# A change to a kernel

A Trainium2 kernel in Tile. Each change is traced through the code before it is run; then its result is given, and at the end why.

## The inputs

From the reference program:

~~~python
D_MODEL = 1024
BATCH = 1
SEQ = 128
DEPTH = 1
DEC_BATCH = 1
DEC_SEQ = 1024
PAST_LEN = 128
GRID_W = 64
HEAD_DIM = 64
WIDTH_A = D_MODEL // 2
N_HEADS_A = WIDTH_A // HEAD_DIM
WIN_R = 8
WIN_C = 16
WIDTH_B = D_MODEL // 4
N_GROUPS_B = 4
GROUP_B = WIDTH_B // N_GROUPS_B
WIDTH_C = D_MODEL // 4
POOL_WINDOWS = (2, 4, 8, 16)
GROUP_C = WIDTH_C // len(POOL_WINDOWS)
Q_BLOCK = 128
EPS = 1e-6
NEG_INF = -1e30
BASE_W = 4 * WIDTH_A + 2 * WIDTH_B + 2 * WIDTH_C
IN_WIDTH = BASE_W + 3 * D_MODEL
SPLIT_POINTS = (WIDTH_A, 2 * WIDTH_A, 3 * WIDTH_A, 4 * WIDTH_A,
                4 * WIDTH_A + WIDTH_B, 4 * WIDTH_A + 2 * WIDTH_B,
                4 * WIDTH_A + 2 * WIDTH_B + WIDTH_C, BASE_W,
                BASE_W + D_MODEL, BASE_W + 2 * D_MODEL)
kernel_name = 'hybrid_natten_fnet_pool_diffusion_step'
_drawn_inputs = setup_inputs
def setup_inputs(seed: int = 0) -> dict:
    key = jax.random.key(seed)
    ks = jax.random.split(key, 20)
    def nrm(k, shape, s):
        return jax.random.normal(k, shape, jnp.float32) * s
    return {
        'x_prompt': nrm(ks[0], (BATCH, SEQ, D_MODEL), 1.0),
        'x_sample': nrm(ks[1], (DEC_BATCH, DEC_SEQ, D_MODEL), 1.0),
        'cache_k': nrm(ks[2], (DEC_BATCH, DEPTH, N_HEADS_A, PAST_LEN, HEAD_DIM), 1.0),
        'cache_v': nrm(ks[3], (DEC_BATCH, DEPTH, N_HEADS_A, PAST_LEN, HEAD_DIM), 1.0),
        'c': nrm(ks[4], (DEC_BATCH, D_MODEL), 1.0),
        'c_ctx': nrm(ks[5], (D_MODEL,), 1.0),
        'norm_g': 1.0 + nrm(ks[6], (DEPTH, D_MODEL), 0.02),
        'w_ada': nrm(ks[7], (DEPTH, D_MODEL, 3 * D_MODEL), 0.5 * D_MODEL ** -0.5),
        'b_ada': nrm(ks[8], (DEPTH, 3 * D_MODEL), 0.01),
        'w_in': nrm(ks[9], (DEPTH, D_MODEL, IN_WIDTH), D_MODEL ** -0.5),
        'q_norm_g': 1.0 + nrm(ks[10], (DEPTH, HEAD_DIM), 0.02),
        'k_norm_g': 1.0 + nrm(ks[11], (DEPTH, HEAD_DIM), 0.02),
        'rpb': nrm(ks[12], (DEPTH, N_HEADS_A, 2 * WIN_R - 1, 2 * WIN_C - 1), 0.1),
        'w_fnet': nrm(ks[13], (DEPTH, WIDTH_B, WIDTH_B), WIDTH_B ** -0.5),
        'w_pool': nrm(ks[14], (DEPTH, len(POOL_WINDOWS), GROUP_C, GROUP_C), GROUP_C ** -0.5),
        'pool_scale': 1.0 + nrm(ks[15], (DEPTH, WIDTH_C), 0.02),
        'p_a': nrm(ks[16], (DEPTH, WIDTH_A, D_MODEL), WIDTH_A ** -0.5),
        'p_b': nrm(ks[17], (DEPTH, WIDTH_B, D_MODEL), WIDTH_B ** -0.5),
        'p_c': nrm(ks[18], (DEPTH, WIDTH_C, D_MODEL), WIDTH_C ** -0.5),
        'w_o': nrm(ks[19], (DEPTH, D_MODEL, D_MODEL), D_MODEL ** -0.5),
    }
def setup_inputs(seed=0):
    import zlib
    import numpy as np
    out = dict(_drawn_inputs(seed))
    spreads = {}
    factors = {'cache_k': 8.0,
     'cache_v': 7.521,
     'norm_g': 2.832,
     'b_ada': 4.419,
     'q_norm_g': 8.0,
     'k_norm_g': 2.739,
     'rpb': 8.0,
     'pool_scale': 8.0}
    for name, (base, spread) in spreads.items():
        noise = np.random.default_rng([zlib.crc32(name.encode()), seed]).standard_normal(out[name].shape)
        drawn = base * np.exp(spread * noise) if base else spread * noise
        out[name] = __import__('jax').numpy.asarray(drawn.astype(out[name].dtype))
    for name, factor in factors.items():
        out[name] = (out[name] * factor).astype(out[name].dtype)
    return out
~~~

## The kernel

This version passes the check below. Parts that the changes do not touch are left out, as marked.

~~~python
from contextlib import ExitStack
import ml_dtypes
import numpy as np
import concourse.bass as bass
import concourse.tile as tile
from concourse import mybir
from concourse.masks import make_identity
from concourse._compat import with_exitstack
F32 = mybir.dt.float32
F32R = mybir.dt.float32r
F16 = mybir.dt.float16
BF16 = mybir.dt.bfloat16
# ... lines 13 to 15 left out
AX = mybir.AxisListType
P = 128
D = 1024
KT = 8
NS = 1024
NT = 1152
CH = 384
EPS = 1e-6
KC0 = (0, 8, 24, 32)
CTYPE = (0, 1, 1, 2)
# ... lines 26 to 33 left out
def mixer_layer(ctx: ExitStack, tc: tile.TileContext, xs, xp, smalls, qgrow, kgrow, bgate, wss, wgate, w1, w3, pw, wo,
                kctx, vctx, rpbp, wfnet, wpool, masks, dftch, dce, dco, dso, dse, dpr, poolw, pooledge,
                y_prompt, y_sample, new_k, new_v):
    nc = tc.nc
    V, S, G, T = nc.vector, nc.scalar, nc.gpsimd, nc.tensor
    pers = ctx.enter_context(tc.tile_pool(name="pers", bufs=1))
# ... lines 40 to 50 stand in the diff
        hi = olp.tile([P, 512], F32R, tag="oh", name=f"oh_{name}", bufs=3)
        lo = olp.tile([P, 512], F32R, tag="ol", name=f"ol_{name}", bufs=3)
        V.tensor_copy(hi[:, :n], raw[:, :n])
        V.tensor_tensor(lo[:, :n], raw[:, :n], hi[:, :n].bitcast(F32), op=ALU.subtract)
        return hi, lo
# ... lines 56 to 74 stand in the diff
        V.tensor_tensor(sc_[:, 1:2], sc_[:, 0:1], shs, op=ALU.mult)
        V.reciprocal(sc_[:, 1:2], sc_[:, 1:2])
    def split16(hi, lo, raw, sc_):
        S.activation(hi, raw, AF.Copy, scale=sc_[:, 0:1])
        V.scalar_tensor_tensor(lo, raw, sc_[:, 0:1], hi, op0=ALU.mult, op1=ALU.subtract)
    def prep(pieces, name):
        unit = {"w": []}
        raws = []
        for i, src in enumerate(pieces):
            n = src.shape[-1]
            raw = wp.tile([P, WU], F32, tag="wr", name=f"wr_{name}{i}", bufs=NR)
# ... lines 86 to 96 stand in the diff
        for i, raw in enumerate(raws):
            n = raw.shape[-1]
            hi = wp.tile([P, WU], F16, tag="wh", name=f"wh_{name}{i}", bufs=8)
            lo = wp.tile([P, WU], F16, tag="wl", name=f"wl_{name}{i}", bufs=8)
# ... lines 101 to 107 left out
    def run(g, n=99):
        r = None
        for _ in range(n):
            x = next(g, None)
            if x is None:
                break
            r = x
        return r
    def mm3(out, lh, ll, rh, rl, first, last):
        T.matmul(out, lh, rh, start=first, stop=False)
        T.matmul(out, lh, rl, start=False, stop=False)
        T.matmul(out, ll, rh, start=False, stop=last)
    ident = pers.tile([P, P], F32, name="ident")
# ... lines 121 to 125 left out
    onesp = pers.tile([P, P], F32, name="onesp")
# ... lines 127 to 131 left out
    mhalf = pers.tile([P, 4], F32, name="mhalf")
    G.memset(mhalf, -0.5)
    col = pers.tile([P, 44], F32, name="col")
    sil = pers.tile([P, KT, 32], F32, name="sil")
# ... lines 136 to 141 left out
    ks_ = pers.tile([P, 8], F32, name="ks_")
    kb_ = pers.tile([P, 8], F32, name="kb_")
    with tc.tile_pool(name="hp", bufs=1, side="right") as hp:
        hh, hl = [], []
        for i in range(2):
            hh.append(hp.tile([P, 4, NT], F16, name=f"hh{i}"))
            hl.append(hp.tile([P, 4, NT], F16, name=f"hl{i}"))
# ... lines 149 to 156 left out
        munits = {}
        def m_load(i):
            if i < len(MORDER):
                munits[i] = prep_m(MORDER[i], f"m{i}")
                run(munits[i], 1)
        def m_ahead(i, c):
            if c == -1 and i + 2 < 9:
                m_load(i + 2)
            if c == -1 and i == 8:
                m_load(10)
            if c == -1 and i > 8:
# ... lines 168 to 174 stand in the diff
        def m_chunk(pt, wus, c):
            for k in range(KT):
                m_step(pt, wus, c, k)
        with tc.tile_pool(name="qkv", bufs=1) as qkv:
            def p1_mm(pt, t, wu, k, first, last):
                a = slice(t * P, (t + 1) * P)
                hi, lo = wu["w"][k // 2]
                b = slice((k % 2) * CH, (k % 2) * CH + CH)
                mm3(pt[:, :CH], hk(hh, k, a), hk(hl, k, a), hi[:, b], lo[:, b], first, last)
            def new_pair(p, wu):
                inv = wu["inv"]
                g = qkv.tile([P, 4, 64], F32, tag="grow", name=f"grow{p}", bufs=1)
                gs4 = qkv.tile([P, 4], F32, tag="gs4", name=f"gs4{p}", bufs=2)
                for i, (row, sc_) in enumerate(((qgb, qs_), (kgb, ks_))):
                    V.tensor_scalar(gs4[:, 2 * i:2 * i + 2], sc_[:, 2 * p:2 * p + 2], inv, None, op0=ALU.mult)
                    V.tensor_tensor(g[:, 2 * i:2 * i + 2], row.unsqueeze(1).to_broadcast([P, 2, 64]),
                                    gs4[:, 2 * i:2 * i + 2].unsqueeze(2).to_broadcast([P, 2, 64]), op=ALU.mult)
                f = qkv.tile([P, 4], F32, tag="vf", name=f"vf{p}", bufs=3)
                i8, sv, un, scv = (f[:, i:i + 1] for i in range(4))
# ... lines 194 to 197 left out
                V.reciprocal(un, sv)
                V.tensor_tensor(un, un, inv, op=ALU.mult)
                V.reciprocal(scv, un)
# ... lines 201 to 250 stand in the diff
                nc.sync.dma_start(qgb, qgrow.to_broadcast([P, 64]))
                nc.sync.dma_start(kgb, kgrow.to_broadcast([P, 64]))
                wa = {}
                xt = {}
                def load_wa(i):
                    w = st.tile([P, 2, 512], F32, tag="wa", name=f"wa{i}", bufs=NWA)
                    nc.sync.dma_start(w, wss[i // 4][:, 2 * (i % 4):2 * (i % 4) + 2])
                    wa[i] = w
# ... lines 259 to 264 stand in the diff
                ex = st.tile([P, 16], F32, name="ex")
# ... lines 266 to 300 stand in the diff
                    if j == 0:
                        pas[b] = bank("p1", f"pa{b}")
                    pa = pas[b]
                    for q in range(2):
# ... lines 305 to 313 stand in the diff
                    pbv = pb[:, :8].rearrange("p (j c) -> p j c", c=2)
                    kk = slice(2 * b, 2 * b + 2)
                    bsh = col[:, 24 + 2 * b:26 + 2 * b].unsqueeze(2).to_broadcast([P, 2, 2])
                    bsc = col[:, 32 + 2 * b:34 + 2 * b].unsqueeze(2).to_broadcast([P, 2, 2])
                    ng = col[:, 16 + 2 * b:18 + 2 * b].unsqueeze(2).to_broadcast([P, 2, 2])
                    V.tensor_tensor(sh[:, kk, :], pbv[:, 0:2], bsh, op=ALU.add)
                    V.tensor_tensor(gs[:, kk, :], pbv[:, 2:4], bsc, op=ALU.add)
                    V.tensor_scalar(gs[:, kk, :], gs[:, kk, :], 1.0, None, op0=ALU.add)
                    V.tensor_tensor(gs[:, kk, :], gs[:, kk, :], ng, op=ALU.mult)
# ... lines 323 to 345 left out
                def h_full(k, eng):
                    for a, c in ((slice(0, NS), 1), (slice(NS, NT), 0)):
                        if eng is S:
                            S.activation(xT[:, k, a], xT[:, k, a], AF.Identity, bias=sh[:, k, c:c + 1], scale=gs[:, k, c:c + 1])
                        else:
                            V.tensor_scalar(xT[:, k, a], xT[:, k, a], gs[:, k, c:c + 1], sh[:, k, c:c + 1], op0=ALU.mult, op1=ALU.add)
                def make_h(k):
                    a = slice(0, NT)
                    S.activation(hk(hh, k, a), xT[:, k], AF.Copy, scale=shs)
                    V.scalar_tensor_tensor(hk(hl, k, a), xT[:, k], shs, hk(hh, k, a), op0=ALU.mult, op1=ALU.subtract)
                def v_scales(vall):
                    vm = st.tile([P, 4], F32, name="vm")
                    V.tensor_reduce(vm, vall, axis=AX.X, op=ALU.max, apply_absolute_value=True)
                    pv = bank("po", "pvm")
# ... lines 360 to 369 left out
                def head_scales(kall):
# ... lines 371 to 381 left out
                    V.tensor_scalar(kd, ident[:8, :8], gm[:, 0:1], None, op0=ALU.mult)
                    pks = bank("po", "pks")
                    T.matmul(pks[:, :8], ones8, kd, start=True, stop=True)
# ... lines 385 to 451 stand in the diff
                    src = bass.AP(tensor=rpbp.tensor, offset=(2 * p + hd) * 23 * 63,
                                  ap=[[63, 8], [1, 16], [1, 993]])
                    nc.sync.dma_start(g[:, :993], src)
                    c["gt"][hd] = g
                def pair_loads(c):
                    p = c["p"]
                    kr = at.tile([P, 2, P], F32, tag="kr", name=f"kr{p}", bufs=1)
                    nc.sync.dma_start(kr, kctx[p])
                    vr = at.tile([P, 3, 2, 64], F32, tag="vr", name=f"vr{p}", bufs=1)
                    nc.sync.dma_start(vr, vctx[p].rearrange("p (r h d) -> p r h d", r=3, h=2))
                    ka = at.tile([P, 2, 1280], F16, tag="ka", name=f"ka{p}", bufs=2)
# ... lines 463 to 490 stand in the diff
                            T.transpose(ov, t_cols(toks[4 * g + j], hd), id16)
                    z = at.tile([P, 2, 512], F16, tag="q", name=f"q{p}_{g}", bufs=4)
                    S.copy(z.rearrange("p a b -> p (a b)"), pq.rearrange("p a b -> p (a b)"))
# ... lines 494 to 497 left out
                def group_k(c, g):
                    p, toks = c["p"], c["toks"]
                    pk = bank("po", f"pk{p}_{g}", (P, 2, 512), F16)
# ... lines 501 to 511 left out
                def setup_prompt(c):
                    p, toks = c["p"], c["toks"]
                    pq = bank("po", f"pqp{p}", (P, 4, P), F16)
                    for i in range(4):
                        T.transpose(pq[:, i], t_cols(toks[8], i), id16)
                    z = at.tile([P, 4, P], F16, tag="pq", name=f"pqz{p}", bufs=2)
# ... lines 518 to 528 left out
                def bias_tile(c, p, hd, rb, ct):
                    key = (hd, rb, ct)
                    if key not in c["bias"]:
                        b = at.tile([P, 16, 32], F32, tag="bias", name=f"bias{p}_{hd}_{rb}_{ct}", bufs=3)
# ... lines 533 to 536 left out
                        c0 = GC0[ct]
# ... lines 538 to 546 left out
                def stage_a(it):
                    p, hd, rb, cb = it["p"], it["hd"], it["rb"], it["cb"]
# ... lines 549 to 552 left out
                    if rb == 2:
                        z, zb = c["pq"]
                        T.matmul(pS[:, :P], z[:, hd], z[:, 2 + hd], start=True, stop=False)
                        T.matmul(pS[:, :P], z[:, hd], zb[:, hd], start=False, stop=True)
# ... lines 557 to 563 stand in the diff
                        T.matmul(pS, c["q"][rb][:, hd, bs],
                                 kx[:, hd].rearrange("p (r c) -> p r c", c=64)[:, r0:r0 + 16, KC0[cb]:KC0[cb] + 32],
                                 start=(i == 0), stop=(i == 1))
# ... lines 567 to 572 left out
                def stage_b(it):
                    tag, n = it["tag"], it["n"]
                    e = it["sn"] if n == 512 else at.tile([P, 512], F32, tag="sn", name=f"e{tag}", bufs=3)
                    sm_ = at.tile([P, 1], F32, tag="sm", name=f"sm{tag}", bufs=3)
                    S.activation(e[:, :n], it["sn"], AF.Exp, bias=it["mn"], scale=-1.0, accum_out=sm_)
                    ri = at.tile([P, 1], F32, tag="ri", name=f"ri{tag}", bufs=4)
                    V.reciprocal(ri, sm_)
# ... lines 580 to 592 stand in the diff
                    key = (rb, cb)
                    if key not in c["yt"]:
                        c["yt"][key] = at.tile([P, P], F32, tag="yt", name=f"yt{p}_{rb}_{cb}", bufs=6)
                    yt = c["yt"][key]
                    po = bank("po", f"po{tag}")
                    nk = n // P
                    pairs = ((0, 0), (0, 1), (1, 0))
# ... lines 600 to 605 left out
                def stage_e(it):
                    c = it["c"]
                    p, hd, rb, cb = it["p"], it["hd"], it["rb"], it["cb"]
# ... lines 609 to 618 left out
                def u_tiles():
                    for i in range(4):
                        for c in range(3):
# ... lines 622 to 633 stand in the diff
                ORDER = [(0, 2, 0), (1, 2, 0), (0, 0, 0), (0, 1, 0), (1, 0, 0), (1, 1, 0),
                         (0, 0, 1), (0, 0, 2), (0, 1, 1), (0, 1, 2), (1, 0, 1), (1, 0, 2), (1, 1, 1), (1, 1, 2),
                         (0, 0, 3), (0, 1, 3), (1, 0, 3), (1, 1, 3)]
                NI = len(ORDER)
# ... lines 638 to 643 stand in the diff
                    nextw["g"] = prep_pair(p) if p < 4 else prep_m(MORDER[0], "m0")
                    run(nextw["g"], 1)
                def next_step():
# ... lines 647 to 649 left out
                def chain():
                    for p in range(5):
                        ev = {}
                        def at_(n, f, *a):
                            ev.setdefault(n, []).append((f, a))
# ... lines 655 to 693 stand in the diff
                            yield
                ch = chain()
# ... lines 696 to 707 stand in the diff
                        it = items[it]
                        if (j + 2) % NI == NI - 1 and it["p"] < 3:
                            load_bias(pairs[it["p"] + 1], 1)
                        it["c"] = pairs[it["p"]]
# ... lines 712 to 729 stand in the diff
        with ExitStack() as bctx:
            th, tl = [None] * 4, [None] * 4
# ... lines 732 to 743 left out
            with ExitStack() as cctx:
# ... lines 745 to 861 left out
                HALVES = dict(oe=(2, 256, dse, 256), ee=(3, 0, dce, 258), oo=(2, 256, dso, 256), eo=(2, 0, dco, 256))
# ... lines 863 to 882 left out
                def over_channels(name, fh, fl):
                    nl, w0 = HALVES[name][:2]
# ... lines 885 to 985 left out
            with tc.tile_pool(name="gp", bufs=1, **TW) as gp:
# ... lines 987 to 1039 left out
        w2 = w2ctx.enter_context(tc.tile_pool(name="w2", bufs=1, side="right", **TW))
# ... lines 1041 to 1059 left out
        HN = NT // 2
# ... lines 1061 to 1066 left out
        with tc.tile_pool(name="ta", bufs=1, side="right", **TW) as tp:
# ... lines 1068 to 1091 left out
            with tc.tile_pool(name="tt", bufs=1, **TW) as tt:
                def combos(k, q):
                    def f(z):
                        return z
# ... lines 1096 to 1132 left out
        gx = ctx.enter_context(tc.tile_pool(name="gx", bufs=1, **TW))
# ... lines 1134 to 1252 left out
    with tc.tile_pool(name="fo", bufs=1, side="right", **TW) as fo:
# ... lines 1254 to 1256 left out
        def m_load(m):
            parts = []
            if m < 6:
                src = gx.tile([P, HN + 64], F32, tag="mr", name=f"mr{m}", bufs=2)
                nc.sync.dma_start(src, m_d[m][:, 512:NT])
                m_split(m, 1, src, slice(0, HN + 64), slice(0, HN + 64))
            else:
                m_split(m, 1, last_m[m - 6, 0], slice(512, HN), slice(0, HN - 512))
                m_split(m, 1, last_m[m - 6, 1], slice(0, HN), slice(HN - 512, NT - 512))
# ... lines 1266 to 1294 left out
    for rb in range(2):
        for ct, cb in ((0, 0), (1, 1), (2, 3)):
# ... lines 1297 to 1324 left out
    pw_ = np.zeros((P, 2), f8)
# ... lines 1326 to 1334 left out
    return dict(masks=mask.reshape(P, -1).astype(ml_dtypes.bfloat16), dftch=dch.reshape(P, -1).astype(f), dce=dce.astype(f),
                dco=dco.astype(f), dso=dso.astype(f), dse=dse.astype(f), dpr=dpr.astype(f), poolw=pw_.astype(f),
                pooledge=pe.reshape(P, -1).astype(f))
# ... lines 1338 to 1361 left out
    vc = a["cache_v"][0, 0].reshape(4, 2, 4, 32, 64)
# ... lines 1363 to 1374 left out
def kernel(**inputs):
# ... lines 1376 to 1383 left out
    for name in _INS:
        a = _np.ascontiguousarray(laid[name])
        arrays[f"in_{name}_dram"] = a
        args.append(nc.dram_tensor(f"in_{name}_dram", a.shape, _mybir.dt.from_np(a.dtype), kind="ExternalInput").ap())
    for i, (shape, dtype) in enumerate(_OUTS):
        dt = _mybir.dt.from_np(_np.dtype(dtype))
        args.append(nc.dram_tensor(f"out_{i}_dram", shape, dt, kind="ExternalOutput").ap())
# ... lines 1391 to 1393 left out
    yp, ys, nk, nv = (r.results[0][f"out_{i}_dram"] for i in range(4))
    return (yp.reshape(1, 128, 1024), ys.reshape(1, 1024, 1024), nk.reshape(1, 1, 8, 128, 64), nv.reshape(1, 1, 8, 128, 64))
~~~

## The check

Each version is built for the chip and then run in the instruction-level simulator with its race detector on. The run must end, and the outputs must be finite and agree with the reference within bounds. A version can fail by a data race, a semaphore race, a deadlock, NaN or inf, wrong values, a read of memory that it has not written, or a refusal by the build. The simulator fills memory that was never written with NaN and refuses most reads of bytes that still belong to an earlier tile. Tile gives a tile its slot at its first write; tiles of one tag take their slots in the order in which the code first writes them, while other ready work may be reordered; a deadlock over slots is found when the kernel is built.

## Change 1, to the kernel above

~~~diff
--- before.py
+++ after.py
@@ -40,11 +40,17 @@
     wctx = ctx.enter_context(ExitStack())
     wp = wctx.enter_context(tc.tile_pool(name="wp", bufs=1))
     pctx = ctx.enter_context(ExitStack())
-    ps = pctx.enter_context(tc.tile_pool(name="ps", bufs=1, space=bass.MemoryType.PSUM))
     dr = ctx.enter_context(tc.tile_pool(name="dr", bufs=1, space=bass.MemoryType.DRAM))
-    BANKS = {"p1": 2, "s": 2, "pt": 2, "po": 2}
+    BANKS = {}
+    psum = {}
+    def banks(name, **counts):
+        pctx.close()
+        psum["pool"] = pctx.enter_context(tc.tile_pool(name=name, bufs=1, space=bass.MemoryType.PSUM, reuse_waits="tile"))
+        BANKS.clear()
+        BANKS.update(counts)
+    banks("psa", p1=3, s=2, pt=1, po=2)
     def bank(tag, name, shape=(P, 512), dt=F32):
-        return ps.tile(list(shape), dt, tag=tag, name=name, bufs=BANKS[tag])
+        return psum["pool"].tile(list(shape), dt, tag=tag, name=name, bufs=BANKS[tag])
     def load_unit(src, n, name):
         raw = wp.tile([P, WU], F32, tag="wr", name=f"or_{name}", bufs=NR)
         nc.sync.dma_start(raw[:, :n], src)
@@ -56,19 +62,23 @@
     def squares(pool, raws, name):
         ss = pool.tile([P, len(raws)], F32, tag="wss", name=f"wss_{name}", bufs=3)
         for i, r in enumerate(raws):
-            n = r.shape[-1]
-            jk = pool.tile([P, 1024], BF16, tag="wjk", name=f"wjk_{name}{i}", bufs=1)
-            S.activation(jk[:, :n], r, AF.Square, scale=1.0 / 16384, accum_out=ss[:, i:i + 1])
+            square(pool, ss, r, i, name)
         return ss
+    def square(pool, ss, r, i, name):
+        n = r.shape[-1]
+        jk = pool.tile([P, 1024], BF16, tag="wjk", name=f"wjk_{name}{i}", bufs=1)
+        S.activation(jk[:, :n], r, AF.Square, scale=1.0 / 16384, accum_out=ss[:, i:i + 1])
     def pow2(x):
         V.tensor_scalar(x.bitcast(I32), x.bitcast(I32), 0x7F800000, None, op0=ALU.bitwise_and)
-    def scale_of(pool, ss, pk, name):
-        n = ss.shape[-1]
-        T.matmul(pk, onesp, ss, start=True, stop=True)
+    def scale_root(pool, pk, name):
         sc_ = pool.tile([P, 3], F32, tag="wsc", name=f"wsc_{name}", bufs=6)
         V.reduce_sum(sc_[:, 2:3], pk, axis=AX.X)
         G.tensor_scalar(sc_[:, 2:3], sc_[:, 2:3], 1e-36, None, op0=ALU.max)
         G.tensor_tensor(sc_[:, 0:1], sc_[:, 2:3], mhalf[:, 0:1], op=ALU.pow)
+        return sc_
+    def scale_of(pool, ss, pk, name):
+        T.matmul(pk, onesp, ss, start=True, stop=True)
+        sc_ = scale_root(pool, pk, name)
         pow2(sc_[:, 0:1])
         return sc_
     def inverse_of(sc_):
@@ -86,11 +96,17 @@
             nc.sync.dma_start(raw[:, :n], src)
             raws.append(raw[:, :n])
         yield unit
-        ss = squares(wp, raws, name)
+        ss = wp.tile([P, len(raws)], F32, tag="wss", name=f"wss_{name}", bufs=3)
+        for i, r in enumerate(raws):
+            square(wp, ss, r, i, name)
+            yield unit
+        pk = bank("po", f"pw_{name}")[:, :len(raws)]
+        T.matmul(pk, onesp, ss, start=True, stop=True)
         yield unit
-        pk = bank("po", f"pw_{name}")
-        sc_ = unit["sc"] = scale_of(wp, ss, pk[:, :len(raws)], name)
+        sc_ = unit["sc"] = scale_root(wp, pk, name)
         unit["inv"] = sc_[:, 1:2]
+        yield unit
+        pow2(sc_[:, 0:1])
         if "ready" in h_scale:
             inverse_of(sc_)
         yield unit
@@ -168,7 +184,7 @@
                 m_load(i + 2)
             if i + 1 < len(MORDER) and c < 2 and not (c == -1 and i == 8):
                 g = munits[i + 1]
-                n = {-1: 1, 0: 1, 1: 9}[c] + (i == 8 and c == 0)
+                n = {-1: 2, 0: 3 + 2 * (i == 8), 1: 9}[c]
                 r = run(g, n)
                 if c == 1:
                     munits[i + 1] = r
@@ -201,50 +217,64 @@
                 v16 = qkv.tile([P, 9, 2, 2, 64], F16, tag="v16", name=f"v16{p}", bufs=2)
                 return {"p": p, "g": g, "inv": inv, "i8": i8, "sv": sv, "un": un, "scv": scv, "v": v16, "toks": {},
                         "v16": v16.rearrange("p t h c d -> p t (h c d)")}
-            def p1_evac(c, t, pt):
+            steps = {"n": 0, "todo": {}, "pool": 0}
+            def later(d, f, *a):
+                steps["todo"].setdefault(steps["n"] + max(1, d), []).append((f, a))
+            def tick():
+                steps["n"] += 1
+                for f, a in steps["todo"].pop(steps["n"], ()):
+                    f(*a)
+            def p1_done(c, t, pt, wait):
                 p = c["p"]
-                sq = qkv.tile([P, 256], F32, tag="sq", name=f"sq{p}_{t}", bufs=1)
+                sq = qkv.tile([P, 256], F32, tag="sq", name=f"sq{p}_{t}", bufs=2)
+                ss = qkv.tile([P, 4], F32, tag="ss", name=f"ss{p}_{t}", bufs=3)
+                rs = qkv.tile([P, 4], F32, tag="rs", name=f"rs{p}_{t}", bufs=3)
+                rg = qkv.tile([P, 4, 64], F32, tag="rg", name=f"rg{p}_{t}", bufs=3)
+                tk = qkv.tile([P, 256], F32, tag="tk", name=f"tk{p}_{t}", bufs=3)
+                t16 = qkv.tile([P, 4, 2, 64], F16, tag="tok", name=f"tok{p}_{t}", bufs=9)
+                pv = pt[:, 256:384].rearrange("p (h d) -> p h d", h=2)
+                tkv = tk.rearrange("p (g d) -> p g d", d=64)
                 S.activation(sq, pt[:, :256], AF.Square, scale=c["i8"])
-                ss = qkv.tile([P, 4], F32, tag="ss", name=f"ss{p}_{t}", bufs=3)
-                V.reduce_sum(ss, sq.rearrange("p (g d) -> p g d", d=64), axis=AX.X)
-                rs = qkv.tile([P, 4], F32, tag="rs", name=f"rs{p}_{t}", bufs=3)
-                G.tensor_scalar(rs, ss, EPS, None, op0=ALU.add)
-                G.tensor_tensor(rs, rs, mhalf, op=ALU.pow)
-                rg = qkv.tile([P, 4, 64], F32, tag="rg", name=f"rg{p}_{t}", bufs=2)
-                G.tensor_tensor(rg, c["g"], rs.unsqueeze(2).to_broadcast([P, 4, 64]), op=ALU.mult)
-                pv = pt[:, 256:384].rearrange("p (h d) -> p h d", h=2)
                 S.activation(c["v"][:, t, :, 0, :], pv, AF.Copy, scale=c["sv"])
-                V.scalar_tensor_tensor(c["v"][:, t, :, 1, :], pv, c["sv"], c["v"][:, t, :, 0, :], op0=ALU.mult, op1=ALU.subtract)
                 if t == 8:
                     vo = qkv.tile([P, P], F32, tag="vo", name=f"vo{p}", bufs=1)
                     S.activation(vo, pt[:, 256:384], AF.Copy, scale=c["inv"])
                     nc.sync.dma_start(new_v[2 * p:2 * p + 2].rearrange("h t d -> t h d"), vo.rearrange("p (h d) -> p h d", h=2))
-                return rg
-            def p1_norm(c, t, pt, rg):
-                p = c["p"]
-                tk = qkv.tile([P, 256], F32, tag="tk", name=f"tk{p}_{t}", bufs=2)
-                tkv = tk.rearrange("p (g d) -> p g d", d=64)
-                V.tensor_tensor(tk, pt[:, :256], rg.rearrange("p g d -> p (g d)"), op=ALU.mult)
-                if t == 8:
-                    nk = qkv.tile([P, 2, 64], F32, tag="nk", name=f"nk{p}", bufs=1)
-                    G.tensor_tensor(nk, tkv[:, 2:4], kb_[:, 2 * p:2 * p + 2].unsqueeze(2).to_broadcast([P, 2, 64]), op=ALU.mult)
-                    nc.sync.dma_start(new_k[2 * p:2 * p + 2].rearrange("h t d -> t h d"), nk)
-                t16 = qkv.tile([P, 4, 2, 64], F16, tag="tok", name=f"tok{p}_{t}", bufs=9)
-                S.copy(t16[:, :, 0], tkv)
-                V.tensor_tensor(t16[:, :, 1], tkv, t16[:, :, 0], op=ALU.subtract)
-                c["toks"][t] = t16
-            late = []
-            def p1_tiles(c, tiles, wu):
+                def roots():
+                    V.reduce_sum(ss, sq.rearrange("p (g d) -> p g d", d=64), axis=AX.X)
+                    G.tensor_scalar(rs, ss, EPS, None, op0=ALU.add)
+                    G.tensor_tensor(rs, rs, mhalf, op=ALU.pow)
+                    G.tensor_tensor(rg, c["g"], rs.unsqueeze(2).to_broadcast([P, 4, 64]), op=ALU.mult)
+                    V.scalar_tensor_tensor(c["v"][:, t, :, 1, :], pv, c["sv"], c["v"][:, t, :, 0, :], op0=ALU.mult, op1=ALU.subtract)
+                def normed():
+                    V.tensor_tensor(tk, pt[:, :256], rg.rearrange("p g d -> p (g d)"), op=ALU.mult)
+                    if t == 8:
+                        nk = qkv.tile([P, 2, 64], F32, tag="nk", name=f"nk{p}", bufs=1)
+                        G.tensor_tensor(nk, tkv[:, 2:4], kb_[:, 2 * p:2 * p + 2].unsqueeze(2).to_broadcast([P, 2, 64]), op=ALU.mult)
+                        nc.sync.dma_start(new_k[2 * p:2 * p + 2].rearrange("h t d -> t h d"), nk)
+                def first_part():
+                    S.copy(t16[:, :, 0], tkv)
+                def second_part():
+                    V.tensor_tensor(t16[:, :, 1], tkv, t16[:, :, 0], op=ALU.subtract)
+                    c["toks"][t] = t16
+                n = steps["n"]
+                steps["pool"] = at = max(n + wait, steps["pool"] + wait // 2 + 1)
+                later(1, roots)
+                later(at - n, normed)
+                later(at - n + 1, first_part)
+                later(at - n + 2, second_part)
+            def p1_tiles(c, tiles, wu, tags, wait):
                 p = c["p"]
                 for t in tiles:
-                    pt = bank({8: "po", 6: "s"}.get(t, "p1") if p == 0 else "p1", f"p1_{p}_{t}")
+                    pt = bank(tags.get(t, "p1"), f"p1_{p}_{t}")
                     for k in range(KT):
                         p1_mm(pt, t, wu, k, k == 0, k == KT - 1)
-                        if k == 6 and late:
-                            p1_norm(*late.pop())
+                        tick()
                         if k == KT - 1:
-                            late.append((c, t, pt, p1_evac(c, t, pt)))
+                            p1_done(c, t, pt, wait)
                         yield
+            man = ExitStack()
+            man.enter_context(tc.manual_schedule())
             with tc.tile_pool(name="st", bufs=1) as st:
                 sm = st.tile([44, P], F32, name="sm")
                 nc.sync.dma_start(sm, smalls)
@@ -259,6 +289,7 @@
                 def load_x(t):
                     xt[t] = st.tile([P, D], F32, tag="xt", name=f"xt{t}", bufs=6)
                     nc.sync.dma_start(xt[t], xs[t * P:(t + 1) * P, :] if t < 8 else xp)
+                V.memset(sil, 0.0)
                 pc = bank("po", "pc")
                 T.transpose(pc[:, :44], sm, ident[:44, :44])
                 V.tensor_copy(col, pc[:, :44])
@@ -266,35 +297,32 @@
                 S.activation(ex, col[:, 0:16], AF.Exp, scale=-1.0)
                 V.tensor_scalar(ex, ex, 1.0, None, op0=ALU.add)
                 V.reciprocal(ex, ex)
-                G.memset(sil, 0.0)
                 V.tensor_tensor(sil[:, :, 0:2].rearrange("p k c -> p c k"), ex.rearrange("p (c k) -> p c k", c=2),
                                 col[:, 0:16].rearrange("p (c k) -> p c k", c=2), op=ALU.mult)
                 V.reduce_sum(pick, ident.rearrange("p (g c) -> p c g", g=4)[:, 0:2], axis=AX.X)
+                xss = {}
                 def xnorms(ts):
-                    ss = st.tile([P, 4], F32, tag="xss", name=f"xss{ts[0]}", bufs=2)
+                    ss = xss[ts] = st.tile([P, 4], F32, tag="xss", name=f"xss{ts[0]}", bufs=2)
                     n = len(ts)
                     for i, t in enumerate(ts):
                         sq = st.tile([P, D], BF16, tag="xsq", name=f"xsq{t}", bufs=1)
                         S.activation(sq, xt[t], AF.Square, scale=1.0 / 32, accum_out=ss[:, i:i + 1])
                     G.tensor_scalar(ss[:, :n], ss[:, :n], EPS, None, op0=ALU.add)
                     G.tensor_tensor(ss[:, :n], ss[:, :n], mhalf[:, :n], op=ALU.pow)
+                def xscale(ts):
                     for i, t in enumerate(ts):
-                        V.tensor_scalar(xt[t], xt[t], ss[:, i:i + 1], None, op0=ALU.mult)
+                        V.tensor_scalar(xt[t], xt[t], xss[ts][:, i:i + 1], None, op0=ALU.mult)
                 early = 5
-                ebank = ["p1", "p1", "s", "s", "pt"]
+                ebank = ["p1", "p1", "p1", "s", "s"]
                 XG = ((0, 1, 2), (3, 4, 5), (6, 7, 8))
                 xT = st.tile([P, KT, NT], F32, name="xT")
-                hn = [0]
-                def x_groups():
-                    for ts in XG:
-                        for k in range(KT):
-                            pt = bank(("pt", "s")[hn[0] % 2], f"xt{k}_{ts[0]}")
-                            hn[0] += 1
-                            n = len(ts) * P
-                            for i, t in enumerate(ts):
-                                T.transpose(pt[:, i * P:(i + 1) * P], xt[t][:, k * P:(k + 1) * P], ident)
-                            S.copy(xT[:, k, ts[0] * P:ts[0] * P + n], pt[:, :n])
-                            yield ts[-1]
+                def x_group(ts):
+                    n = len(ts) * P
+                    for k in range(KT):
+                        pt = bank(("s", "pt", "s")[k % 3], f"xt{k}_{ts[0]}")
+                        for i, t in enumerate(ts):
+                            T.transpose(pt[:, i * P:(i + 1) * P], xt[t][:, k * P:(k + 1) * P], ident)
+                        (V.tensor_copy if k % 2 == 0 else S.copy)(xT[:, k, ts[0] * P:ts[0] * P + n], pt[:, :n])
                 pas = {}
                 def ada_piece(i):
                     b, j = divmod(i, 4)
@@ -305,9 +333,12 @@
                         k = 2 * j + q
                         g = 32 * (k % 4)
                         T.matmul(pa[g:g + 32], sil[:, k], wa[i][:, q], start=(k < 4), stop=(k >= 4), tile_position=(0, g))
+                ars = {}
+                def ada_row(b):
+                    ars[b] = st.tile([P, 512], F32, tag="ar", name=f"ar{b}", bufs=1)
+                    S.copy(ars[b], pas[b])
                 def ada_end(b):
-                    ar = st.tile([P, 512], F32, tag="ar", name=f"ar{b}", bufs=1)
-                    S.copy(ar, pas[b])
+                    ar = ars[b]
                     pb = bank("po", f"pb{b}")
                     for j in range(4):
                         T.matmul(pb[:, 2 * j:2 * j + 2], ar[:, j * P:(j + 1) * P], pick, start=True, stop=True)
@@ -385,67 +416,91 @@
                     V.tensor_scalar(qs_, pks[:, :8], -0.125, None, op0=ALU.mult)
                     V.reciprocal(ks_, pks[:, :8])
                     V.tensor_copy(kb_, pks[:, :8])
-                xg = x_groups()
                 prep0 = prep_pair(0)
-                for what in ("w0", "w1", 0, 1, 2, "w2", "w3", 3, 4, 5, "w4", "w5"):
+                wu0 = None
+                for what in ("w0", "w1", 0, 1, 2, "w2", "w3", 3, 4, 5, "w4", "w5", "w6", "w7", 6, 7, 8, "w8", "w9", "w10", "w11"):
                     load_x(what) if isinstance(what, int) else load_wa(int(what[1:]))
-                for i in range(16):
-                    ada_piece(i)
-                    if i + 6 < 16:
-                        if i == 6:
-                            run(prep0, 1)
-                        load_wa(i + 6)
-                    if i == 1:
-                        xnorms(XG[0])
-                        run(xg, 8)
-                        for t in XG[2]:
-                            load_x(t)
-                    if i == 3:
-                        xnorms(XG[1])
-                        run(xg, 8)
-                    if i == 7:
-                        xnorms(XG[2])
-                        run(xg, 8)
-                    if i % 4 == 3:
-                        ada_end(i // 4)
-                    if i == 11:
-                        for k in range(6):
-                            h_full(k, (S, V)[k % 2])
-                        wu0 = run(prep0, 6)
+                run(prep0, 1)
+                for i in range(12, 16):
+                    load_wa(i)
                 kall = st.tile([64, 4, 2, P], F32, tag="wa", name="kall", bufs=NWA)
                 nc.sync.dma_start(kall, kctx[:, 0:64].rearrange("a p h t -> p a h t"))
                 vall = st.tile([P, 4, P], F32, tag="wa", name="vall", bufs=NWA)
                 nc.sync.dma_start(vall, vctx[:, :, 0:P].rearrange("a p d -> p a d"))
+                ada_piece(0)
+                ada_piece(1)
+                xnorms(XG[0])
+                xscale(XG[0])
+                ada_piece(2)
+                ada_piece(3)
+                ada_row(0)
+                x_group(XG[0])
+                ada_end(0)
+                xnorms(XG[1])
+                xscale(XG[1])
+                ada_piece(4)
+                ada_piece(5)
+                x_group(XG[1])
+                ada_piece(6)
+                ada_piece(7)
+                ada_row(1)
+                xnorms(XG[2])
+                ada_end(1)
+                ada_piece(8)
+                xscale(XG[2])
+                x_group(XG[2])
+                for i in (9, 10, 11):
+                    ada_piece(i)
+                for k in range(4):
+                    h_full(k, (S, V)[k % 2])
+                ada_row(2)
+                ada_end(2)
+                run(prep0, 4)
+                h_full(4, V)
+                h_full(5, V)
+                ada_piece(12)
+                run(prep0, 1)
+                ada_piece(13)
+                run(prep0, 1)
+                ada_piece(14)
+                run(prep0, 3)
+                ada_piece(15)
+                ada_row(3)
+                ada_end(3)
                 hm = scale_h()
-                wu = wu0
+                wu0 = wu = run(prep0, 2)
+                make_h(0)
                 inverse_of(wu["sc"])
                 c0 = None
                 pts = [bank(ebank[t], f"p1_0_{t}") for t in range(early)]
-                for k in range(KT):
+                for k in range(6):
+                    for t in range(early):
+                        p1_mm(pts[t], t, wu, k, k == 0, False)
+                    if k == 0:
+                        make_h(1)
+                        h_full(6, V)
                     if k == 1:
-                        h_full(6, V)
+                        make_h(2)
+                        h_full(7, S)
+                    if k + 2 < KT and k > 1:
+                        make_h(k + 1)
                     if k == 2:
-                        h_full(7, S)
-                    make_h(k)
-                    if k < 6:
-                        for t in range(early):
-                            p1_mm(pts[t], t, wu, k, k == 0, False)
-                    if k == 3:
                         v_bound(hm)
                         head_scales(kall)
+                    if k == 3:
                         v_scales(vall)
+                    if k == 5:
+                        make_h(7)
                         c0 = new_pair(0, wu)
                 for t in range(early):
                     for k in (6, 7):
                         p1_mm(pts[t], t, wu, k, False, k == KT - 1)
-                    if late:
-                        p1_norm(*late.pop())
-                    late.append((c0, t, pts[t], p1_evac(c0, t, pts[t])))
+                        tick()
+                    p1_done(c0, t, pts[t], 8)
             yT_d = dr.tile([4, P, NT], F32, name="yT_d")
             u_d = dr.tile([4, P, NT], F32, name="u_d")
             with tc.tile_pool(name="at", bufs=1, reuse_waits="tile") as at:
                 mk = at.tile([P, 6, 12, 32], BF16, name="mk")
-                nc.sync.dma_start(mk, masks.rearrange("p (a b c) -> p a b c", a=6, b=12))
                 def load_bias(c, hd):
                     p = c["p"]
                     g = at.tile([P, 1008], F32, tag="gt", name=f"gt{p}_{hd}", bufs=3)
@@ -463,28 +518,32 @@
                     kb = at.tile([P, 2, 1280], F16, tag="kb", name=f"kb{p}", bufs=2)
                     c.update(kr=kr, vr=vr, ka=ka, kb=kb, q=[], bias={}, yt={}, vw=[], gt={})
                     load_bias(c, 0)
-                def pair_cached(c):
+                def cached_k(c, hd):
                     p = c["p"]
-                    kh = at.tile([P, 2, P], F16, tag="kh", name=f"kh{p}", bufs=1)
-                    kl = at.tile([P, 2, P], F16, tag="kl", name=f"kl{p}", bufs=1)
-                    for hd in range(2):
-                        f = ks_[:, 2 * p + hd:2 * p + hd + 1]
-                        S.activation(kh[:, hd], c["kr"][:, hd], AF.Copy, scale=f)
-                        V.scalar_tensor_tensor(kl[:, hd], c["kr"][:, hd], f, kh[:, hd], op0=ALU.mult, op1=ALU.subtract)
-                    for hd in range(2):
+                    kh = at.tile([P, P], F16, tag="kh", name=f"kh{p}{hd}", bufs=2)
+                    kl = at.tile([P, P], F16, tag="kl", name=f"kl{p}{hd}", bufs=2)
+                    f = ks_[:, 2 * p + hd:2 * p + hd + 1]
+                    S.activation(kh, c["kr"][:, hd], AF.Copy, scale=f)
+                    def rest():
+                        V.scalar_tensor_tensor(kl, c["kr"][:, hd], f, kh, op0=ALU.mult, op1=ALU.subtract)
                         for dst, up, dn in ((c["ka"], kh, kl), (c["kb"], kl, kh)):
                             d = dst[:, hd, 768:1024].rearrange("p (i a c) -> p i a c", i=4, a=2)
                             for src, r in ((up, slice(0, 64)), (dn, slice(64, P))):
-                                V.tensor_copy(d[r], src[r, hd].rearrange("p (i c) -> p i c", i=4).unsqueeze(2).to_broadcast([64, 4, 2, 32]))
+                                V.tensor_copy(d[r], src[r].rearrange("p (i c) -> p i c", i=4).unsqueeze(2).to_broadcast([64, 4, 2, 32]))
+                    later(1, rest)
+                def cached_v(c):
+                    p = c["p"]
                     vc = at.tile([P, 3, 2, 2, 64], F16, tag="vc", name=f"vc{p}", bufs=2)
                     S.activation(vc[:, :, :, 0, :], c["vr"], AF.Copy, scale=c["scv"])
-                    V.scalar_tensor_tensor(vc[:, :, :, 1, :], c["vr"], c["scv"], vc[:, :, :, 0, :], op0=ALU.mult, op1=ALU.subtract)
                     c["vc"] = vc.rearrange("p r h c d -> p r (h c d)")
+                    def rest():
+                        V.scalar_tensor_tensor(vc[:, :, :, 1, :], c["vr"], c["scv"], vc[:, :, :, 0, :], op0=ALU.mult, op1=ALU.subtract)
+                    later(1, rest)
                 def t_cols(t16, grp):
                     return t16[:, grp].rearrange("p c d -> p (c d)")
                 def group_q(c, g):
                     p, toks = c["p"], c["toks"]
-                    pq = bank("pt", f"pq{p}_{g}", (P, 2, 512), F16)
+                    pq = bank("po", f"pq{p}_{g}", (P, 2, 512), F16)
                     for hd in range(2):
                         for j in range(4):
                             ov = pq[:, hd].rearrange("p (b r c) -> p r b c", b=4, c=16)[:, 2 * j:2 * j + 2]
@@ -557,7 +616,7 @@
                         V.tensor_reduce(mn, pS[:, :P], axis=AX.X, op=ALU.min)
                         it.update(sn=pS[:, :P], mn=mn, n=P, vl=[c["v16"][:, 8, hs2]])
                         return
-                    bt = bias_tile(c, p, hd, rb, CTYPE[cb])
+                    bt = c["bias"][hd, rb, CTYPE[cb]]
                     bs = slice(cb * P, (cb + 1) * P)
                     r0 = 0 if rb == 0 else 4
                     for i, kx in enumerate((c["ka"], c["kb"])):
@@ -580,13 +639,14 @@
                     it.update(e=e, ri=ri)
                 def stage_c(it):
                     tag, n = it["tag"], it["n"]
-                    pt = bank("pt", f"pt{tag}")
+                    pt = it["pt"] = bank("pt", f"pt{tag}")
                     for j in range(n // P):
                         T.transpose(pt[:, j * P:(j + 1) * P], it["e"][:, j * P:(j + 1) * P], ident)
-                    pts = at.tile([P, 2, 512], F16, tag="pts", name=f"pts{tag}", bufs=2)
+                    pts = it["pts"] = at.tile([P, 2, 512], F16, tag="pts", name=f"pts{tag}", bufs=2)
                     S.copy(pts[:, 0, :n], pt[:, :n])
-                    V.tensor_tensor(pts[:, 1, :n], pt[:, :n], pts[:, 0, :n], op=ALU.subtract)
-                    it["pts"] = pts
+                def stage_c2(it):
+                    n, pts = it["n"], it["pts"]
+                    V.tensor_tensor(pts[:, 1, :n], it["pt"][:, :n], pts[:, 0, :n], op=ALU.subtract)
                 def stage_d(it):
                     tag, n, c = it["tag"], it["n"], it["c"]
                     p, hd, rb, cb = it["p"], it["hd"], it["rb"], it["cb"]
@@ -622,12 +682,16 @@
                             pt = bank("p1", f"u{i}_{c}")
                             for k in range(KT):
                                 m_step(pt, munits[i], c, k)
-                                if c == 0 and k == 0:
-                                    m_ahead(i, -1)
-                                if k == 4 and c < 2:
-                                    m_ahead(i, c)
+                                tick()
+                                n = c * KT + k
+                                if n == 0:
+                                    m_load(i + 2)
+                                if n in (2, 4, 8, 10, 13, 15, 18):
+                                    r = run(munits[i + 1], 1)
+                                    if n == 18:
+                                        munits[i + 1] = r
                                 if k == KT - 1:
-                                    ut = qkv.tile([P, CH], F32, tag="ut", name=f"ut{i}_{c}", bufs=1)
+                                    ut = qkv.tile([P, CH], F32, tag="ut", name=f"ut{i}_{c}", bufs=2)
                                     S.activation(ut, pt[:, :CH], AF.Copy, scale=munits[i]["inv"])
                                     nc.sync.dma_start(u_d[i][:, c * CH:(c + 1) * CH], ut)
                                 yield
@@ -638,6 +702,12 @@
                 items = [dict(p=p, hd=hd, rb=rb, cb=cb, tag=f"{p}_{hd}_{rb}_{cb}", last=(i == NI - 1))
                          for p in range(4) for i, (hd, rb, cb) in enumerate(ORDER)]
                 pairs = [c0, None, None, None]
+                BIASES = []
+                for hd, rb, cb in ORDER:
+                    if rb < 2 and (hd, rb, CTYPE[cb]) not in BIASES:
+                        BIASES.append((hd, rb, CTYPE[cb]))
+                first_use = [min(i for i, (hd, rb, cb) in enumerate(ORDER) if rb < 2 and (hd, rb, CTYPE[cb]) == b) for b in BIASES]
+                bias_at = {p * NI + f: (p, b) for p in range(4) for f, b in zip(first_use, BIASES)}
                 nextw = {}
                 def next_load():
                     p = nextw["p"]
@@ -655,39 +725,44 @@
                         nextw["p"] = p + 1
                         if p == 0:
                             c, wu = c0, wu0
+                            next_load()
+                            nc.sync.dma_start(mk, masks.rearrange("p (a b c) -> p a b c", a=6, b=12))
                             pair_loads(c)
-                            next_load()
-                            at_(1, pair_cached, c)
-                            at_(11, group_q, c, 0)
-                            at_(14, group_k, c, 0)
-                            at_(20, setup_prompt, c)
-                            at_(16, load_bias, c, 1)
-                            for n in (9, 13, 17, 20, 23, 26):
-                                at_(n, next_step)
-                            gen = p1_tiles(c, (8, 5, 6, 7), wu)
+                            load_bias(c, 1)
+                            for n in range(2, 13):
+                                at_(2 * n, next_step)
+                            at_(10, cached_k, c, 0)
+                            at_(12, cached_k, c, 1)
+                            at_(14, cached_v, c)
+                            at_(19, group_q, c, 0)
+                            at_(22, group_k, c, 0)
+                            at_(28, setup_prompt, c)
+                            gen = p1_tiles(c, (8, 5, 6, 7), wu, {8: "pt", 5: "po", 6: "p1", 7: "p1"}, 8)
                         elif p < 4:
                             wu = nextw["wu"]
                             c = pairs[p] = new_pair(p, wu)
                             at_(10, pair_loads, c)
+                            at_(18, next_load)
                             at_(20, setup_prompt, c)
-                            at_(18, next_load)
-                            at_(24, pair_cached, c)
-                            for n in (36, 42, 48, 53, 58, 63):
+                            at_(24, cached_k, c, 0)
+                            at_(27, cached_k, c, 1)
+                            at_(29, cached_v, c)
+                            for n in (32, 34, 36, 38) + (42, 44, 47) + (50, 54, 58, 62) if p < 3 else (34, 37, 42, 44, 47, 50, 54):
                                 at_(n, next_step)
                             at_(52, group_q, c, 0)
-                            at_(55, group_k, c, 0)
+                            at_(56, group_k, c, 0)
                             if p == 3:
-                                at_(66, m_load, 1)
-                            gen = p1_tiles(c, (8, 0, 1, 2, 3, 4, 5, 6, 7), wu)
+                                at_(60, m_load, 1)
+                            gen = p1_tiles(c, (8, 0, 1, 2, 3, 4, 5, 6, 7), wu, {}, 6)
                         else:
                             munits[0] = nextw["wu"]
-                            at_(6, lambda: p1_norm(*late.pop()))
                             gen = u_tiles()
                         if p > 0:
                             b = pairs[p - 1]
                             at_(4, windows, b)
-                            at_(12, group_q, b, 1)
-                            at_(15, group_k, b, 1)
+                            d = 6 if p == 1 else 0
+                            at_(11 + d, group_q, b, 1)
+                            at_(14 + d, group_k, b, 1)
                         for n, _ in enumerate(gen):
                             for f, a in ev.get(n, ()):
                                 f(*a)
@@ -696,12 +771,12 @@
                 def fill(n):
                     for _ in range(n):
                         next(ch, None)
-                fill(32 + 13)
-                LEAD = 16
-                done, want = 13.0, 13.0
+                fill(32 + 21)
+                LEAD = 17
+                done, want = 21.0, 21.0
                 for j in range(-2, len(items) + 2):
                     it = j + 2
-                    want += (72 - 13) / (LEAD - 1) if it < LEAD - 1 else (312 - 72) / (len(items) + 4 - LEAD + 1)
+                    want += (72 - 21) / (LEAD - 1) if it < LEAD - 1 else (312 - 72) / (len(items) + 4 - LEAD + 1)
                     q = int(want - done + 1e-6)
                     done += q
                     if it < len(items):
@@ -712,18 +787,25 @@
                         if "yT" not in it["c"]:
                             it["c"]["yT"] = at.tile([P, NT], F32, tag="yT", name=f"yT{it['p']}", bufs=1)
                         stage_a(it)
+                    if 0 <= j + 1 < len(items):
+                        stage_b(items[j + 1])
                     fill(min(1, q))
                     if 0 <= j - 2 < len(items):
                         stage_e(items[j - 2])
-                    if 0 <= j + 1 < len(items):
-                        stage_b(items[j + 1])
                     if 0 <= j < len(items):
                         stage_c(items[j])
                     if 0 <= j - 1 < len(items):
                         stage_d(items[j - 1])
+                    if 0 <= j < len(items):
+                        stage_c2(items[j])
+                    if j + 3 in bias_at:
+                        p, b = bias_at[j + 3]
+                        bias_tile(pairs[p], p, *b)
                     fill(q - 1)
                 for _ in ch:
                     pass
+            man.close()
+        banks("psb", p1=2, s=2, pt=2, po=2)
         olp = wctx.enter_context(tc.tile_pool(name="olp", bufs=1, reuse_waits="tile"))
         TW = dict(reuse_waits="tile")
         yctx = ctx.enter_context(ExitStack())
~~~

### Trace

1. The diff, hunk by hunk.
- PSUM: `banks("psa", p1=3, s=2, pt=1, po=2)`, later `banks("psb", p1=2, s=2, pt=2, po=2)`.
- `square` and `scale_root` are split out of `squares` and `scale_of`, and `prep` is cut into finer yields; `pk` stays on "po".
- `m_ahead` counts change.
- `p1_evac`/`p1_norm` become `p1_done` with deferred `roots`, `normed`, `first_part` and `second_part`, run by `tick()`. Bufs: sq 2, rg 3, tk 3.
- `tc.manual_schedule()` opens before pool "st".
- Startup is reordered: loads first, `x_group`, `ada_row`, make_h one ahead.
- `pair_cached` splits into `cached_k` and `cached_v`; `group_q` moves to "po"; biases are made ahead (`bias_at`); `stage_c2` is split off; `u_tiles` ticks and steps the weights.
- The chain's event numbers, `LEAD` and the fill counts change.

2. PSUM total: 3+2+1+2 = 8 banks, and 2+2+2+2 = 8. The Trainium skill (PSUM) gives 8 banks per partition. `pctx.close()` precedes the second pool. Closed.

3. Does `prep0` get all its steps? With 4 pieces (`wu["w"][k // 2]`, k to 7): load 1, squares 4, matmul 1, root 1, pow2 1, splits 4 = 12, one yield per split being assumed since those lines are left out. The runs are 1+4+1+1+3+2 = 12. The chain gives the next pair 1 by `next_load` and 11 by `next_step`. Consistent.

4. Startup loads: do they block the sync queue for ever? Loads now precede their readers in the code. `xt` has 6 bufs, so xt6 waits for the transposes of xt0. These need `ada_piece(0..3)`, whose w0 to w3 sit earlier on the queue, and xt0 to xt2, also earlier. NWA is left out; with 6, w6 waits on piece 0, w10 on piece 4, w12 on piece 6, and each needs only earlier loads. A wait on a reader printed later is harmless when that reader sits on another engine and needs nothing behind the blocked instruction. No cycle here.

5. make_h coverage: make_h(0) is before the loop; then k=0 gives 1, k=1 gives 2, k=2 gives 3, k=3 gives 4, k=4 gives 5, and k=5 gives 6 and 7. Each `p1_mm` at k follows make_h(k). `h_full(6)` and `h_full(7)` precede make_h(6) and make_h(7). Closed.

6. Early tiles by ticks. Tile t=0 is done at tick 2 with wait 8: normed at max(10, 5) = 10. Then done at 4, 6, 8, 10 gives normed at 15, 20, 25, 30. Roots run at 3, 5, 7, 9, 11. `rg` has 3 slots, so the fourth rg is written by G at tick 9 while rg0 is read by `normed` at tick 10. Is this a cycle? G's write waits on V's `normed` of t=0. V reaches it after only the `scalar_tensor_tensor` of roots(3), which needs pt and S's output, not the blocked G instruction. V goes on and G is released. rg4 at tick 11 waits for tick 15 in the same way; rg for t=8 at 19 waits for 20. No printed V instruction in between needs the blocked G work. Not a cycle by itself.

7. PSUM lives for pair 0: t=8 on "pt" ticks 11-18, normed 35. t=5 on "po" 19-26, normed 40. t=6 on "p1" 27-34, normed 45. t=7 on "p1" 35-42, normed max(50, 50) = 50. The p1 slots of early t=0 and t=1 are last read at 10 and 15, before ticks 27 and 35. `group_q` at n=19 (tick 30) needs toks 0..3; the last is set at 27. `setup_prompt` at n=28 (tick 39) needs toks[8], set at 37. Closed.

8. The pair boundary, where deferred work crosses into the next pair. At tick 42 `p1_done` for t=7 of pair 0 registers `later(1, roots)`, due at tick 43. The generator yields, its 32 tiles steps end, and the next `next(ch)` runs the `p < 4` branch:
`c = pairs[p] = new_pair(p, wu)`. This comes before any `tick()` of pair 1.
`new_pair` makes `g = qkv.tile([P, 4, 64], F32, tag="grow", ..., bufs=1)` and writes it at once with `V.tensor_tensor(g[:, 2 * i:2 * i + 2], ...)`.
With one slot, that write must wait for every reader of pair 0's g.

9. Who reads pair 0's g last? The deferred `roots` of t=7: `G.tensor_tensor(rg, c["g"], rs.unsqueeze(2)...)`, with c bound to pair 0. It is emitted at tick 43, after `new_pair(1)`. So V's write of grow1 waits on a G instruction of tick 43.

10. Can that G instruction run while V is blocked, as in step 6? Its operand `rs` comes from `G.tensor_scalar(rs, ss, EPS, ...)`, whose `ss` comes from `V.reduce_sum(ss, sq...)`, the first line of the same `roots`. That reduce_sum is emitted at tick 43, on V, behind the write of grow1. The chain is:
- V write of grow1 waits for G's rg multiply (slot release).
- G's rg multiply waits for G's rs.
- rs waits for V's reduce_sum of t=7.
- V's reduce_sum stands behind V's write of grow1.
The Trainium skill (TensorE) states that VectorE is strict FIFO, so once this order is issued nothing overtakes. The block lies inside `man.enter_context(tc.manual_schedule())`, closed only by `man.close()` after the chain, so the emitted order is the one kept.

11. Might another printed line break it? `grow` keeps bufs=1 in the unchanged line; c0's g is the first tile and grow1 the second. Nothing runs the pending roots between the last yield of `p1_tiles` and `new_pair`; `tick()` is called only in the early loop, `p1_tiles` and `u_tiles`. The earlier version ran the rg multiply inside `p1_evac`, before `new_pair`, so the single slot sufficed. The suspicion stands, and recurs at pairs 2 and 3.

12. Remaining places. `gs4` has two bufs and is read only in `new_pair`. `group_q(b,1)` at n=17 of pair 1 is tick 60, after toks[7] at 52; in later pairs n=11 is 12 ticks after done, second_part 8 after. Bias: `bias_at` keys start at index 2 and the tile for j+3 is made before the next iteration's `stage_a`; `c["bias"]` is then filled. `stage_c2` writes the low half after `stage_d(items[j-1])` and before `stage_d` of its own item. Closed.

13. Weighing: the grow cycle is certain under the order kept and involves no timing. Step 6's rg order is weaker and by itself resolves across engines; were the order enforced globally it too would be a deadlock. Nothing printed gives an earlier fault of another kind. The forecast is a deadlock over the single "grow" slot, found when the kernel is built.

Verdict before the run: it deadlocks (chance of passing: 7 in 100).

### Result

The version deadlocked.

~~~text
DeadlockException: Deadlock detected!
Tile grow1_1026 (needed by I-1029, InstTensorTensor from kernel.py::206) is waiting for a slot of tag 'grow' of pool 'qkv' (bufs=1); all of that tag's slots are held by grow0_630.
Tile p1_1_0_1106 (needed by I-1107, InstMatmult from kernel.py::133) is waiting for a slot of tag 'p1' of pool 'psa' (bufs=3); all of that tag's slots are held by p1_0_6_885, p1_0_7_965, p1_1_8_1041.
If the tiles on a line above must be live at the same time, raise bufs= for their tag or give some of them another tag.
  line 1473, in kernel: with _tile.TileContext(nc) as tc:
~~~

## Trying a fix

Steps 8 to 10 found this: `grow1`, written in `new_pair(1)`, waits for `grow0`, the one slot of `grow`, still owed its read in t=7's `roots`. The blocked `p1_1_0` line follows: held `p1_0_6` and `p1_0_7` need later Vector reads. The write must follow those `roots`.

~~~diff
--- before.py
+++ after.py
@@ -202,8 +202,10 @@
                 g = qkv.tile([P, 4, 64], F32, tag="grow", name=f"grow{p}", bufs=1)
                 gs4 = qkv.tile([P, 4], F32, tag="gs4", name=f"gs4{p}", bufs=2)
-                for i, (row, sc_) in enumerate(((qgb, qs_), (kgb, ks_))):
-                    V.tensor_scalar(gs4[:, 2 * i:2 * i + 2], sc_[:, 2 * p:2 * p + 2], inv, None, op0=ALU.mult)
-                    V.tensor_tensor(g[:, 2 * i:2 * i + 2], row.unsqueeze(1).to_broadcast([P, 2, 64]),
-                                    gs4[:, 2 * i:2 * i + 2].unsqueeze(2).to_broadcast([P, 2, 64]), op=ALU.mult)
+                def gains():
+                    for i, (row, sc_) in enumerate(((qgb, qs_), (kgb, ks_))):
+                        V.tensor_scalar(gs4[:, 2 * i:2 * i + 2], sc_[:, 2 * p:2 * p + 2], inv, None, op0=ALU.mult)
+                        V.tensor_tensor(g[:, 2 * i:2 * i + 2], row.unsqueeze(1).to_broadcast([P, 2, 64]),
+                                        gs4[:, 2 * i:2 * i + 2].unsqueeze(2).to_broadcast([P, 2, 64]), op=ALU.mult)
+                later(1, gains)
                 f = qkv.tile([P, 4], F32, tag="vf", name=f"vf{p}", bufs=3)
                 i8, sv, un, scv = (f[:, i:i + 1] for i in range(4))
~~~

At tick 43 the list now runs the old pair's `roots` before `gains`, because `p1_done` registered first, so the slot's last reader precedes the new write. Pair 0 writes its gains at tick 1, before `roots` at tick 3; pair 1 first reads at tick 51. No SBUF is added, whereas a second buffer would need 1 KiB per partition. A slot fault later in the chain could still be hidden behind this one. Chance of passing: 77 in 100.

The patched version passed the check.

The run confirms that the cycle on "grow" is gone and that the patched order builds and gives right values; it was not run on a chip. The patch cures the fault at all pair boundaries, since each later pair passes through `new_pair`. It gives up computing the next gains before the pending `roots`. "The write must follow those `roots`" holds while `grow` has one slot; a second slot, `bufs=2`, would also break this wait.

## Why change 1 failed

A tile's first write waits while all slots of its tag are held, as the message states, so the last reader of the tile that holds the slot may not depend on work queued behind that write. That `tc.manual_schedule()` keeps the emitted order is read from its name and the result, as its body is not printed. Before the change the multiply ran inside `p1_evac`, ahead of the next `new_pair`.

On a chip. The build stops while the instructions are being ordered, so no program exists and nothing reaches a chip.

The trace in hindsight. Steps 8 to 10 decided it, and they hold. Step 10 rested on a guess that `manual_schedule` keeps the emitted order, and the result supports it. Step 3 assumed one yield per split, and step 4 took NWA as 6; both rest on left-out lines. The doubt that step 13 kept about the three "rg" slots of step 6 is settled: the patched version has the same `bufs=3` and the same ticks, and it builds. The message's second line, on "p1", was not foretold, but it follows from the same block on V.

To carry over. When a reader of a tile is moved into a deferred callback under a fixed emission order, check, wherever a new tile takes over the slot, whether its first write is emitted before the last pending callback that reads the old tile, and whether that callback needs, directly or through other engines, an instruction queued behind that write.
